# A change to a kernel

A Trainium2 kernel in raw Bass. Each change is traced through the code before it is run; then its result is given, and at the end why.

## The inputs

From the reference program:

~~~python
D_MODEL = 1024
BATCH = 1
SEQ = 512
DEPTH = 2
CHUNK = 64
HEAD_DIM = 64
CONV_WIDTH = 4
ROPE_THETA = 10000.0
EPS = 1e-6
N_BRANCH = 4
LRU_WIDTH = D_MODEL
LRU_BLOCKS = D_MODEL // HEAD_DIM
LRU_BLOCK = LRU_WIDTH // LRU_BLOCKS
LRU_C = 8.0
SSD_WIDTH = D_MODEL
SSD_HEAD_DIM = 64
SSD_HEADS = SSD_WIDTH // SSD_HEAD_DIM
SSD_GROUPS = 2
SSD_STATE = 128
SSD_CONV_CH = SSD_WIDTH + 2 * SSD_GROUPS * SSD_STATE
SWA_HEADS = D_MODEL // HEAD_DIM
SWA_KV_HEADS = 4
SWA_WIDTH = SWA_HEADS * HEAD_DIM
SWA_KV_WIDTH = SWA_KV_HEADS * HEAD_DIM
WINDOW = 128
WINDOW_CHUNKS = WINDOW // CHUNK
DIFF_HEADS = D_MODEL // (2 * HEAD_DIM)
DIFF_WIDTH = DIFF_HEADS * 2 * HEAD_DIM
Q_BLOCK = 128
IN_SIZES = (LRU_WIDTH, LRU_WIDTH,
            SSD_WIDTH, SSD_CONV_CH, SSD_HEADS,
            SWA_WIDTH, SWA_KV_WIDTH, SWA_KV_WIDTH, SWA_WIDTH,
            DIFF_WIDTH, DIFF_WIDTH, DIFF_WIDTH, DIFF_WIDTH,
            N_BRANCH * D_MODEL)
D_IN = sum(IN_SIZES)
~~~

The reference program's inputs, by name, type and shape:

~~~text
x: float32 [1, 512, 1024]
pre_norm_g: float32 [2, 1024]
w_in: float32 [2, 1024, 15376]
b_merge: float32 [2, 4096]
lru_conv_w: float32 [2, 4, 1024]
lru_conv_b: float32 [2, 1024]
lru_w_r: float32 [2, 16, 64, 64]
lru_b_r: float32 [2, 1024]
lru_w_i: float32 [2, 16, 64, 64]
lru_b_i: float32 [2, 1024]
lru_lambda: float32 [2, 1024]
ssd_conv_w: float32 [2, 4, 1536]
ssd_conv_b: float32 [2, 1536]
ssd_dt_bias: float32 [2, 16]
ssd_a_log: float32 [2, 16]
ssd_d: float32 [2, 16]
ssd_norm_g: float32 [2, 1024]
swa_sinks: float32 [2, 16]
diff_lq1: float32 [2, 64]
diff_lk1: float32 [2, 64]
diff_lq2: float32 [2, 64]
diff_lk2: float32 [2, 64]
diff_norm_g: float32 [2, 128]
w_branch: float32 [2, 4, 1024, 1024]
w_out: float32 [2, 1024, 1024]
post_norm_g: float32 [2, 1024]
~~~

## The kernel

This version passes the check below. Parts that the changes do not touch are left out, as marked.

~~~python
import math
from contextlib import ExitStack
import numpy as np
import concourse.bass as bass
from concourse import mybir
F32 = mybir.dt.float32
F16 = mybir.dt.float16
BF16 = mybir.dt.bfloat16
ACT = mybir.ActivationFunctionType
ALU = mybir.AluOpType
AX = mybir.AxisListType.X
P = 128
D = 1024
S = 512
L = 2
KT = D // P
ST = S // P
HD = 64
PW = 256
# ... lines 20 to 31 left out
PANELS = []
for _j in range(4):
    PANELS += [("xa", _j, "in", C_XA + PW * _j), ("ga", _j, "in", C_GA + PW * _j)]
PANELS += [("conv", 8, "in", C_XBC + D), ("conv", 10, "in", C_XBC + D + PW),
           ("kc", 0, "in", C_KC), ("vc", 0, "in", C_VC)]
for _g in range(2):
    PANELS += [("conv", 4 * _g, "in", C_XBC + 2 * _g * PW), ("conv", 4 * _g + 2, "in", C_XBC + (2 * _g + 1) * PW),
               ("z", 2 * _g, "in", C_Z + 2 * _g * PW), ("z", 2 * _g + 1, "in", C_Z + (2 * _g + 1) * PW)]
def _merge(n):
    out = []
    for c in range(4):
        out += [("mg", 4 * n + c, "in", C_MG + n * D + PW * c), ("br", 4 * n + c, "br", PW * c)]
    return out
PANELS += _merge(0)
for _j in range(4):
    PANELS += [("qc", _j, "in", C_QC + PW * _j), ("gc", _j, "in", C_GC + PW * _j)]
PANELS += _merge(1)
for _j in range(4):
    PANELS += [("qd", _j, "in", C_QD + PW * _j), ("vd", _j, "in", C_VD + PW * _j),
               ("kd", _j, "in", C_KD + PW * _j), ("gd", _j, "in", C_GD + PW * _j)]
PANELS += _merge(2) + _merge(3)
PANELS += [("out", c, "out", PW * c) for c in range(4)]
NP = len(PANELS)
SLOT = {(k, i): p for p, (k, i, _, _) in enumerate(PANELS)}
OUT0 = SLOT[("out", 0)]
# ... lines 57 to 60 left out
VECTOR_FREES = {"xa", "conv", "ga", "z", "gc", "gd", "br", "out"}
ROTATED = ("kc", "qc", "qd", "kd")
SSD_SLOT = [16, 17, 18, 19, 21, 22, 23, 24]
SSD_END = {20: 0, 25: 1}
TURN_OF = {SLOT[("conv", _i)] + (2 if _i == 8 else 1): _i for _i in (8, 0, 2, 4, 6)}
SWA0 = SLOT[("qc", 0)] + 3
DIFF0 = SLOT[("qd", 0)] + 5
# ... lines 68 to 78 stand in the diff
        return 8, 14
    if p in SSD_SLOT:
        return 11, 14
    return 8, 12
def splits_in(p):
    if p + 1 >= OUT0:
# ... lines 85 to 90 left out
def dve_frees(tile):
    return sum(freed_by_vector(t) for t in range(tile + 1))
def transposed_before(p):
    return sum(2 for q in range(p - 1) if PANELS[q][0] == "conv" and PANELS[q][1] != 10)
def gate_writes(tile):
    return sum(PANELS[t // 2][0] in ("ga", "z", "gc", "gd", "mg") for t in range(tile))
def gate_user(n):
    t = [t for t in range(2 * NP) if PANELS[t // 2][0] in ("ga", "z", "gc", "gd", "mg")][n]
    return t + 2 if PANELS[t // 2][0] == "mg" else t
def gate_uses(tile):
    return sum(PANELS[t // 2][0] in ("ga", "z", "gc", "gd") for t in range(tile + 1))
def conv_tiles(p):
    return 2 * sum(q < p for q in CONV_SLOTS)
K_ID, K_TRI, K_ONES, K_COS, K_SIN = 0, 128, 256, 384, 896
# ... lines 105 to 109 left out
def program(nc, x, w_in, w_branch, w_out, w_r, w_i, cols_a, cols_b, rows, post_g, consts, out):
    ctx = ExitStack()
    with ctx:
# ... lines 113 to 118 left out
        X = sb("X", [P, 11264])
        Y = sb("Y", [P, 8416])
        stage = sb("stage", [P, NS, KT, PW])
        wsp = sb("wsp", [P, NB, 2, KT, PW], F16)
        G = sb("G", [P, 2, S])
        T = sb("T", [P, 1024])
        K = sb("K", [P, K_KEPT])
# ... lines 126 to 133 left out
        PS = ctx.enter_context(nc.psum_tensor("PS", [P, 8, 512], F32))
        ident, tri, ones = (K[:, a:a + P] for a in (K_ID, K_TRI, K_ONES))
# ... lines 136 to 146 left out
        CT = X[:, 1024:2048].rearrange("p (g s) -> p g s", g=2)
# ... lines 148 to 150 left out
        sE = X[:, 0:1024].rearrange("p (e g n) -> p e g n", e=2, g=4)
        sPT = X[:, 2048:3072].rearrange("p (e g n) -> p e g n", e=2, g=4)
        sy = X[:, 4096:4608].rearrange("p (e u n) -> p e u n", e=2, u=2)
# ... lines 154 to 165 left out
        vC = Y[:, 2048:3072].rearrange("p (c n) -> p c n", c=ST)
        vE = Y[:, 7168:8192].rearrange("p (c n) -> p c n", c=ST)
        qC = [Y[:, 3072 + 1024 * b:4096 + 1024 * b].bitcast(F16).rearrange("p (u c t n) -> p t u c n", u=2, c=8, t=2) for b in range(2)]
        qC_chunks = [Y[:, 3072 + 1024 * b:4096 + 1024 * b].bitcast(F16).rearrange("p (u c n) -> p u c n", u=2, c=8) for b in range(2)]
        gC = [Y[:, 5120 + 1024 * b:6144 + 1024 * b].rearrange("p (u s) -> p u s", u=2) for b in range(2)]
# ... lines 171 to 212 left out
                "eps_set", "tables_in", "first_late"]
        names = ["next_in", "next_late", "stored", "next_turned", "next_cols", "next_hi", "wbd_zero", "wbd_in", "post_in",
                 "load0", "load1", "hi_done", "lo_done", "tile_done", "act_free", "dve_free", "gate_ready",
                 "act_chain", "dve_chain", "pool_chain",
                 "xn_T", "h_hi", "h_lo", "dt_raw", "sp_in", "sp_exp", "dta_ready", "cs_done", "cs_ready", "dec_ready", "lru_par",
                 "conv_first", "lru_gates", "lru_a", "lru_v", "lru_w", "lru_a2", "lru_vv", "lru_ww", "lru_beta", "lru_bw",
# ... lines 219 to 225 stand in the diff
        load = [s["load0"], s["load1"]]
        x_in = [s["x_in0"], s["x_in1"], s["x_in2"], s["x_in3"]]
        def split_part(p, h):
            if p < OUT0:
                return wsp[:, p % NB, h]
            return wo[:, h, :, PW * (p - OUT0):PW * (p - OUT0) + PW]
        def panel_source(p, of_layer):
            kind, i, which, c0 = PANELS[p]
            if which == "in":
                src = w_in[bass.ds(of_layer, 1), :, c0:c0 + PW]
            elif which == "br":
                src = w_branch[bass.ds(of_layer * 4 + i // 4, 1), :, c0:c0 + PW]
            else:
                src = w_out[bass.ds(of_layer, 1), :, c0:c0 + PW]
# ... lines 240 to 250 left out
        def start_tensor(pe, landed, turned):
            pe.wait_ge(landed, 64)
            pe.transpose(PS[:, 4, 0:A_N], rowsA, ident[0:A_N, 0:A_N])
            pe.transpose(PS[:, 5, 0:B_N], rowsB, ident[0:B_N, 0:B_N]).then_inc(turned, 1)
# ... lines 255 to 316 left out
        def _(sp):
# ... lines 318 to 322 left out
            for r, w in enumerate((w_r, w_i)):
                for o in range(2):
                    sp.dma_start(wbd[HD * o:HD * o + HD, :, r, HD * o:HD * o + HD],
                                 w[bass.ds(layer, 1)].rearrange("a (t o) i j -> o i (a t) j", o=2)[o])\
                        .then_inc(s["wbd_in"], 16)
            for p in range(2, NP):
                load_panel(p)
                if p >= 4 and PANELS[p - 4][0] in ROTATED:
# ... lines 331 to 333 left out
                    for t, (own, other) in enumerate(((slice(0, HD), slice(HD, P)), (slice(HD, P), slice(0, HD)))):
# ... lines 335 to 348 left out
            sp.wait_ge(s["y_lo"], 32)
# ... lines 350 to 361 left out
        def _(pe):
            def mm(o, a, b, start, stop):
                return pe.matmul(o, a, b, start=start, stop=stop, skip_group_check=True)
            def wait_bank(tile):
                if tile >= 4:
                    if freed_by_vector(tile - 4):
                        pe.wait_ge(s["dve_free"], dve_frees(tile - 4))
                    else:
                        pe.wait_ge(s["act_free"], act_frees(tile - 4))
            def operand(p):
# ... lines 372 to 374 left out
                if which == "br":
                    n = i // 4
                    if n == 1:
                        pe.wait_ge(s["yb_hi"], 8)
                        pe.wait_ge(s["yb_lo"], 8)
                    else:
                        pe.wait_ge(s["y_lo"], {0: 8, 2: 24, 3: 32}[n])
                    return Y_HI[n % 2], Y_LO[n % 2]
                return Y_HI[0], Y_LO[0]
            def beside(p, step):
# ... lines 385 to 390 stand in the diff
                    middle(p)
            def tile_product(p, u):
                b = p % NB
                tile = 2 * p + u
                hi, lo = operand(p)
                if u == 0 and 0 < p <= OUT0:
# ... lines 397 to 400 left out
                if p >= OUT0:
                    q, half = p - OUT0, slice(S * u, S * u + S)
                    for k in range(KT):
# ... lines 404 to 406 left out
                        mm(bank, a, wo[:, 0, k, half], k == 0, False)
                        mm(bank, a, wo[:, 1, k, half], False, False)
                        last = mm(bank, al, wo[:, 0, k, half], False, k == KT - 1)
                elif PANELS[p][0] in ("z", "vc", "vd"):
                    for h in range(2):
                        q = 2 * u + h
                        o = bank[:, PW * h:PW * h + PW]
                        for k in range(KT):
# ... lines 415 to 417 left out
                            mm(o, a, wsp[:, b, 0, k, :], k == 0, False)
                            mm(o, a, wsp[:, b, 1, k, :], False, False)
                            last = mm(o, al, wsp[:, b, 0, k, :], False, k == KT - 1)
                else:
                    for k in range(KT):
# ... lines 423 to 427 left out
                        mm(bank, wh, hi[:, k, :], k == 0, False)
                        mm(bank, wh, lo[:, k, :], False, False)
                        last = mm(bank, wl, hi[:, k, :], False, k == KT - 1)
                last.then_inc(s["tile_done"], 1)
            def before(p):
                if p in SSD_SLOT:
                    q = SSD_SLOT.index(p)
                    g, c = divmod(q, 4)
                    if q == 0:
                        pe.wait_ge(s["conv_silu"], 8)
                        pe.wait_ge(s["y_lo"], 8)
# ... lines 439 to 441 left out
                    if q == 4:
                        pe.wait_ge(s["yb_hi"], 4)
                        pe.wait_ge(s["yb_lo"], 4)
                    pe.wait_ge(s["xt_read"], transposed_before(p))
                    mm(PS[:, 4, 0:P], BT[:, g, c * P:c * P + P], CT[:, g, c * P:c * P + P], True, True)
                    pe.wait_ge(s["ssd_tri"], 2 * q + 2)
                    for h in range(2):
                        for part16 in range(2):
# ... lines 450 to 455 stand in the diff
                        j, i = divmod(n, 4)
                        if n == 0:
                            pe.wait_ge(s["yb_hi"], 8)
# ... lines 459 to 466 stand in the diff
                                q = qC_chunks[j % 2][:, u, 2 * i + c, :]
                                o = PS[:, 4 + 2 * e, P * (2 * c + u):P * (2 * c + u) + P]
                                if c:
                                    mm(o, q, kC[:, j % 2, j // 2, both], True, False)
                                    last = mm(o, q, kloC[:, j % 2, j // 2, both], False, True)
                                    continue
                                mm(o[:, 0:HD], q, kC[:, j % 2, j // 2, own], True, False)
                                mm(o[:, 0:HD], q, kloC[:, j % 2, j // 2, own], False, True)
                                if i:
                                    mm(o[:, HD:P], q, kC[:, j % 2, j // 2, prev], True, False)
                                    mm(o[:, HD:P], q, kloC[:, j % 2, j // 2, prev], False, True)
                                else:
                                    mm(o[:, HD:P], maskQ, maskK[:, 0:HD], True, True)
                        last.then_inc(s["sw_s"], 1)
                if DIFF0 <= p < DIFF0 + 16:
                    for e in range(2):
# ... lines 483 to 486 left out
                        if n == 0:
                            pe.wait_ge(s["sw_y"], 16)
# ... lines 489 to 494 left out
                        for t in range(2):
                            o = PS[:, 4 + 2 * e + t, 0:(i + 1) * P]
                            q, keys = qD[h2 % 2][:, t, u, i * P:i * P + P], slice(0, (i + 1) * P)
                            mm(o, q, kD[h2 % 2][:, t, u, keys], True, False)
                            mm(o, q, kloD[h2 % 2][:, t, u, keys], False, False)
                            last = mm(o[:, i * P + HD:i * P + P], maskQ, maskK[:, P + HD:PW], False, True)
                        last.then_inc(s["df_s"], 1)
            def between(p):
                if p == 0:
                    for q in range(ST):
                        for k in range(KT):
                            o = PS[:, 4, 16 * q:16 * q + 16]
                            mm(o, hT[:, 0, k, q * P:q * P + P], dtws[:, 0, k, :], k == 0, False)
                            mm(o, hT[:, 0, k, q * P:q * P + P], dtws[:, 1, k, :], False, False)
                            last = mm(o, hT[:, 1, k, q * P:q * P + P], dtws[:, 0, k, :], False, k == KT - 1)
                    last.then_inc(s["dt_raw"], 1)
                if p == 1:
                    pe.wait_ge(s["dta_ready"], 1)
                    d = dta.rearrange("p c j -> p (c j)")
                    mm(PS[:, 5, 0:64], tri, d, True, True)
                    mm(PS[:, 6, 0:64], ones, d, True, True).then_inc(s["cs_done"], 1)
                if p in SSD_SLOT:
                    q = SSD_SLOT.index(p)
                    g, c = divmod(q, 4)
                    pe.wait_ge(s["ssd_mt"], q + 1)
                    pe.wait_ge(s["ssd_x"], q + 1)
                    for j in range(8):
                        mm(PS[:, 4, HD * j:HD * j + HD], est[:, j, :], xdt[:, j, :], True, True)
                    if c > 0:
                        pe.wait_ge(s["ssd_st"], 3 * g + c)
                        last = mm(PS[:, 6, :], CT[:, g, c * P:c * P + P], state.rearrange("p j n -> p (j n)"), True, True)
# ... lines 526 to 538 stand in the diff
                        pe.wait_ge(s["df_a"], n + 1)
# ... lines 540 to 545 stand in the diff
                        t = 2 * PANELS[p - 1][1] + u
                        if t == 0:
                            pe.wait_ge(s["wbd_in"], 64)
                            pe.wait_ge(s["dec_ready"], 1)
                        if t >= 2:
                            pe.wait_ge(s["lru_w"], t - 1)
                            pe.wait_ge(s["lru_v"], t - 1)
                        pe.wait_ge(s["dve_free"], dve_frees(2 * SLOT[("xa", t // 2)] + u))
                        mm(PS[:, 4 + 2 * u, :], wbd[:, t, 0, :], cbuf[:, u, :], True, True)
                        mm(PS[:, 5 + 2 * u, :], wbd[:, t, 1, :], cbuf[:, u, :], True, True).then_inc(s["lru_gates"], 1)
            def middle(p):
                if p in TURN_OF:
                    i = TURN_OF[p]
                    for u in range(2):
                        n = [8, 0, 2, 4, 6].index(i) * 2 + u
                        pe.wait_ge(s["conv_silu"], conv_tiles(SLOT[("conv", i)]) - 8 + 1 + u)
                        if n == 0:
                            pe.wait_ge(s["y_lo"], 8)
# ... lines 564 to 568 left out
                        for q in range(ST):
                            last = pe.transpose(PS[:, 5 + 2 * u, q * P:q * P + P], src[:, q * P:q * P + P], ident)
                        last.then_inc(s["xt_done"], 1)
                if p in SSD_END:
                    g = SSD_END[p]
                    pe.wait_ge(s["ssd_norm"], g + 1)
                    pe.wait_ge(s["ssd_y"], 4 * g + 4)
                    for t in range(4):
# ... lines 577 to 595 stand in the diff
                        h2, u, i = n // 8, (n // 4) % 2, n % 4
                        pe.wait_ge(s["df_Tr"], n + 1)
                        for b in range(i + 1):
                            last = mm(PS[:, 5 + 2 * e, 0:P], dPT[:, e, P * b:P * b + P], vD[h2 % 2][:, b, P * u:P * u + P],
                                      b == 0, b == i)
                        last.then_inc(s["df_o"], 1)
                if p in DIFF_END:
                    h2 = DIFF_END[p]
                    pe.wait_ge(s["df_n"], h2 + 1)
                    for u in range(2):
                        if p < DIFF0 + 16:
                            pe.wait_ge(s["df_Tr"], 2 * (p - DIFF0) + 1 + u)
                        for i in range(4):
                            last = pe.transpose(PS[:, 4 + 2 * u, P * i:P * i + P], dO[:, 4 * u + i, :], ident)
                        last.then_inc(s["df_nT"], 1)
            for k in range(KT):
                for q in range(ST):
                    last = pe.transpose(PS[:, k, q * P:q * P + P], Mseq[:, q, k * P:k * P + P], ident)
                last.then_inc(s["xn_T"], 1)
# ... lines 615 to 621 left out
        def _(act):
# ... lines 623 to 636 left out
            def copy(o, i, scale=1.0):
                return act.activation(o, i, ACT.Copy, scale=scale)
            def evacuate(p, u):
# ... lines 640 to 643 left out
                if kind in ("ga", "z", "gc", "gd", "mg"):
                    n = gate_writes(tile)
                    if n >= 2:
                        act.wait_ge(s["dve_free"], dve_frees(gate_user(n - 2)))
# ... lines 648 to 665 left out
                elif kind in ROTATED:
# ... lines 667 to 669 left out
                    if kind == "qd" and i == 0:
                        act.wait_ge(s["y_lo"], 24)
                    copy(rraw[:, u, :], bank, IWS if kind in ("kc", "kd") else IWS / 8).then_inc(s["act_free"], 1)
                elif kind in ("vc", "vd"):
                    if kind == "vd" and i >= 2:
                        act.wait_ge(s["df_o"], 8 * (i - 1))
                    dst = vC if kind == "vc" else vD[i % 2]
                    copy(dst[:, 2 * u:2 * u + 2, :].rearrange("p c n -> p (c n)"), bank, IWS).then_inc(s["act_free"], 1)
# ... lines 678 to 683 stand in the diff
                    act.wait_ge(s["lru_par"], 1)
                    for u in range(2):
                        t = 2 * j + u
                        act.wait_ge(s["lru_gates"], t + 1)
                        link(act.activation(rbuf[:, u, :], PS[:, 4 + 2 * u], ACT.Tanh, scale=0.5, bias=halfA[:, A_BR + t:A_BR + t + 1]))
                        act.activation(abuf[:, u, :], rbuf[:, u, :], ACT.Exp, scale=nsp4[:, t:t + 1], bias=nsp4[:, t:t + 1])\
# ... lines 690 to 696 left out
                if p > 0 and PANELS[p - 1][0] == "conv":
                    for u in range(2):
                        n = conv_tiles(p - 1) + u
                        act.wait_ge(s["dve_free"], dve_frees(2 * (p - 1) + u))
# ... lines 701 to 712 left out
                    act.wait_ge(s["ssd_y"], 4 * g + 4)
                    for c in range(ST):
                        link(act.activation(est.rearrange("p j l -> p (j l)")[:, 0:S], z[g][:, c, :], ACT.Square,
                                            accum_out=gss[:, c:c + 1]))
                    act.activation(gss, gss, ACT.Sqrt, scale=1.0 / (512 * P * P), bias=eps).then_inc(s["ssd_ss"], 1)
                if SWA0 <= p < SWA0 + 8:
# ... lines 719 to 726 stand in the diff
                        act.activation(sd[:, e], sd[:, e], ACT.Exp).then_inc(s["sw_e"], 1)
                if DIFF0 <= p < DIFF0 + 16:
                    for e in range(2):
                        n = 2 * (p - DIFF0) + e
                        nk = (n % 4 + 1) * P
                        act.wait_ge(s["df_m"], n + 1)
# ... lines 733 to 740 left out
            def between(p):
                if p > 0 and PANELS[p - 1][0] == "ga":
# ... lines 743 to 745 left out
                    for u in range(2):
                        t = 2 * j + u
                        act.wait_ge(s["lru_y"], t + 1)
                        copy(Y_HI[0][:, t, :], hbuf[:, u, :]).then_inc(s["y_hi"], 1)
# ... lines 750 to 753 left out
                    act.wait_ge(s["lam_e"], 1)
                    act.activation(lsum, lsum, ACT.Exp).then_inc(s["lam_e"], 1)
                if p == 1:
                    act.wait_ge(s["cs_done"], 1)
                    act.wait_ge(s["cs_ready"], 1)
                    act.activation(ecs.rearrange("p c j -> p (c j)"), PS[:, 5, 0:64], ACT.Exp)
# ... lines 760 to 771 stand in the diff
                        nk = (n % 4 + 1) * P
                        act.wait_ge(s["df_T"], n + 1)
                        if n >= 2:
                            act.wait_ge(s["df_o"], n - 1)
                        copy(dPT[:, e, 0:nk], PS[:, 4 + 2 * e, 0:nk]).then_inc(s["df_Tr"], 1)
            def middle(p):
                if p - 1 in DIFF_END:
                    h2 = DIFF_END[p - 1]
                    for u in range(2):
                        act.wait_ge(s["df_y"], 2 * h2 + u + 1)
                        if h2 == 0 and u == 0:
                            act.wait_ge(s["tile_done"], 2 * (SLOT[("br", 7)] + 1))
                        copy(Y_HI[1][:, 2 * h2 + u, :], dy[:, u, :]).then_inc(s["y_hi"], 1)
                if p in TURN_OF:
                    i = TURN_OF[p]
                    for u in range(2):
# ... lines 788 to 790 left out
                        if i == 8:
                            copy(Bseq[:, :, P * u:P * u + P], src).then_inc(s["xt_read"], 1)
                        else:
                            t = (i + u) % 4
                            copy(xs[i // 4][:, :, P * t:P * t + P], src, 0.5).then_inc(s["xt_read"], 1)
                if p in SSD_END:
                    g = SSD_END[p]
                    for t in range(4):
                        f = 4 * g + t
                        act.wait_ge(s["ssd_T"], f + 1)
                        copy(Y_HI[1][:, f, :], PS[:, 4 + t, :], colB[:, B_NG + f:B_NG + f + 1]).then_inc(s["yb_hi"], 1)
                if p in DIFF_END:
                    act.wait_ge(s["df_nT"], 2 * DIFF_END[p] + 2)
                if DIFF0 <= p < DIFF0 + 16:
                    for e in range(2):
                        n = 2 * (p - DIFF0) + e
                        act.wait_ge(s["df_o"], n + 1)
                        copy(dO[:, n % 8, :], PS[:, 5 + 2 * e, 0:P])
# ... lines 809 to 812 left out
                if p > 0 and PANELS[p - 1][0] in ROTATED:
                    kind, i = PANELS[p - 1][0:2]
                    dst = {"kc": kC, "qc": qC[i % 2], "qd": qD[i % 2], "kd": kD[i % 2]}[kind]
                    if kind == "qc" and i >= 2:
                        act.wait_ge(s["sw_s"], 4 * (i - 1))
                    if kind in ("qd", "kd") and i >= 2:
                        act.wait_ge(s["df_s"], 8 * (i - 1))
                    if kind == "qc" and i == 0:
                        act.wait_ge(s["ssd_out"], 8)
                    act.wait_ge(s["rope_done"], rope_index(p - 1) + 1)
# ... lines 823 to 831 stand in the diff
                            act.wait_ge(s["tile_done"], 2 * (SLOT[("br", 3)] + 1))
                        copy(Y_HI[0][:, 2 * j:2 * j + 2, i * P:i * P + P], sy[:, e]).then_inc(s["y_hi"], 1)
                if PANELS[p][0] == "br" and PANELS[p][1] >= 12:
                    i = PANELS[p][1] - 12
                    for u in range(2):
                        act.wait_ge(s["m_acc"], 16 + 2 * i + u + 1)
                        if i == 0 and u == 0:
                            act.wait_ge(s["tile_done"], 2 * (SLOT[("br", 11)] + 1))
                        copy(Y_HI[0][:, 2 * i + u, :], M[:, 2 * i + u, :], 1.0 / P).then_inc(s["m_hi"], 1)
            for k in range(KT):
# ... lines 842 to 847 stand in the diff
                evacuate(p, 0)
                between(p)
                middle(p)
                evacuate(p, 1)
                after(p)
                if p >= OUT0:
# ... lines 854 to 862 left out
        def _(dve):
# ... lines 864 to 868 left out
            def stt(o, a, c, b, op0, op1):
                return dve.scalar_tensor_tensor(out=o, in0=a, scalar=c, in1=b, op0=op0, op1=op1)
            def tt(o, a, b, op):
                return dve.tensor_tensor(o, a, b, op)
            def split_lo(n):
                p = LOADS[n]
                dve.wait_ge(s["hi_done"], n)
                stt(split_part(p, 1), stage[:, n % NS], WS, split_part(p, 0), ALU.mult, ALU.subtract).then_inc(s["lo_done"], 1)
            def convolve(u, bank, taps, col, step):
                for k in (2, 1):
                    link(stt(cbuf[:, u, 3 - k:S], bank[:, 0:S - 3 + k], taps[:, col + step * k:col + step * k + 1], cbuf[:, u, 3 - k:S],
                             ALU.mult, ALU.add))
                stt(cbuf[:, u, 3:S], bank[:, 0:S - 3], taps[:, col:col + 1], cbuf[:, u, 3:S], ALU.mult, ALU.add).then_inc(s["dve_free"], 1)
            def evacuate(p, u):
                kind, i, _, _ = PANELS[p]
                tile = 2 * p + u
                bank = PS[:, tile % 4]
                if kind in ("ga", "z", "gc", "gd"):
                    dve.wait_ge(s["gate_ready"], gate_uses(tile))
                    if kind == "ga":
                        dst, g, b = gbuf[:, u, :], G[:, u], bank
                    elif kind == "z":
                        dst = z[i // 2][:, 2 * u:2 * u + 2, PW * (i % 2):PW * (i % 2) + PW]
                        g, b = G[:, u].rearrange("p (c n) -> p c n", c=2), bank.rearrange("p (c n) -> p c n", c=2)
                    else:
                        dst, g, b = (gC if kind == "gc" else gD)[i % 2][:, u, :], G[:, u], bank
                    stt(dst, g, 1.0, b, ALU.add, ALU.mult).then_inc(s["dve_free"], 1)
                elif kind in ("xa", "conv"):
                    dve.wait_ge(s["conv_first"], conv_tiles(p) + u + 1)
                    if kind == "xa":
                        convolve(u, bank, tapsA, 2 * i + u, 8)
                    else:
                        convolve(u, bank, tapsB, i + u, 12)
                    dve.wait_ge(s["dve_free"], dve_frees(tile))
                elif kind == "br":
# ... lines 904 to 912 left out
                    stt(dst, G[:, u], 1.0, bank, ALU.add, ALU.mult).then_inc(s["dve_free"], 1)
# ... lines 914 to 922 left out
            def softplus():
# ... lines 924 to 934 left out
                for k in (11, 9, 7, 5, 3):
                    link(stt(t, t, 1.0 / k, q, ALU.add, ALU.mult))
                link(stt(t, t, 1.0, u, ALU.add, ALU.mult))
                link(stt(sp_, t, 2.0, rl, ALU.mult, ALU.add))
                return sp_
            def scores_in(p):
                if SWA0 <= p < SWA0 + 8:
                    for e in range(2):
                        n = 2 * (p - SWA0) + e
# ... lines 944 to 946 left out
                        dve.wait_ge(s["sw_s"], n + 1)
# ... lines 948 to 951 left out
                        dve.tensor_scalar(m, m, -1.0, None, ALU.mult).then_inc(s["sw_m"], 1)
# ... lines 953 to 958 left out
            def before(p):
                if p > 0 and PANELS[p - 1][0] == "ga":
                    j = PANELS[p - 1][1]
                    for u in range(2):
                        t = 2 * j + u
                        dve.wait_ge(s["lru_a2"], t + 1)
                        stt(vbuf[:, u, :], rbuf[:, u, :], 1.0, vbuf[:, u, :], ALU.add, ALU.mult).then_inc(s["lru_vv"], 1)
                        dve.wait_ge(s["lru_w"], t + 1)
                        stt(wbuf[:, u, :], wbuf[:, u, :], 1.0, cbuf[:, u, :], ALU.add, ALU.mult).then_inc(s["lru_ww"], 1)
                    dve.wait_ge(s["lru_ww"], 2 * j + 2)
                if p > 0 and PANELS[p - 1][0] == "conv":
                    i = PANELS[p - 1][1]
                    for u in range(2):
                        n = conv_tiles(p - 1) + u - 8
                        dve.wait_ge(s["conv_tanh"], n + 1)
                        if i >= 8:
                            dst = (BT if i == 8 else CT)[:, u, :]
                            link(stt(dst, rbuf[:, u, :], 1.0, cbuf[:, u, :], ALU.add, ALU.mult))
                            dve.tensor_scalar(dst, dst, 0.5, None, ALU.mult).then_inc(s["conv_silu"], 1)
                        else:
                            if n >= 6:
                                dve.wait_ge(s["xt_done"], n - 3)
                            stt(wbuf[:, u, :], rbuf[:, u, :], 1.0, cbuf[:, u, :], ALU.add, ALU.mult).then_inc(s["conv_silu"], 1)
# ... lines 982 to 993 left out
                if SWA0 <= p < SWA0 + 8:
                    for e in range(2):
                        n = 2 * (p - SWA0) + e
                        dve.wait_ge(s["sw_e"], n + 1)
                        link(tt(srin[:, e], ssum[:, e], sd[:, e], ALU.add))
                        link(dve.reciprocal(srin[:, e], srin[:, e]))
                        tt(sE[:, e], sE[:, e], srin[:, e].unsqueeze(2).to_broadcast([P, 4, P]), ALU.mult)\
                            .then_inc(s["sw_n"], 1)
                if DIFF0 <= p < DIFF0 + 16:
                    for e in range(2):
                        n = 2 * (p - DIFF0) + e
                        nk = (n % 4 + 1) * P
                        dve.wait_ge(s["df_e"], n + 1)
                        link(dve.reciprocal(drin[:, e], dsum[:, e]))
                        link(tt(drin[:, e, 1:2], drin[:, e, 1:2], nlam, ALU.mult))
                        if n >= 2:
                            dve.wait_ge(s["df_T"], n - 1)
                        link(dve.tensor_scalar(dA[:, e, 0:nk], dE[:, e, 0, 0:nk], drin[:, e, 0:1], None, ALU.mult))
                        stt(dA[:, e, 0:nk], dE[:, e, 1, 0:nk], drin[:, e, 1:2], dA[:, e, 0:nk], ALU.mult, ALU.add).then_inc(s["df_a"], 1)
            def between(p):
                if p > 0 and PANELS[p - 1][0] == "ga":
                    j = PANELS[p - 1][1]
                    for u in range(2):
                        t = 2 * j + u
                        dve.wait_ge(s["lru_bw"], t + 1)
                        if t >= 2:
                            dve.wait_ge(s["y_lo"], t - 1)
                        link(dve.tensor_tensor_scan(hbuf[:, u, :], abuf[:, u, :], wbuf[:, u, :], 0.0, ALU.mult, ALU.add))
                        stt(hbuf[:, u, :], hbuf[:, u, :], 1.0 / 256, gbuf[:, u, :], ALU.mult, ALU.mult).then_inc(s["lru_y"], 1)
# ... lines 1023 to 1027 left out
                if p == 0:
# ... lines 1029 to 1031 left out
                    link(stt(spw[:, 0, 0:64].rearrange("p (c j) -> p c j", c=ST), PS[:, 4, 0:64].rearrange("p (c j) -> p c j", c=ST),
# ... lines 1033 to 1036 left out
                    stt(dta, dtv, -1.0, ea.unsqueeze(1).to_broadcast([P, ST, 16]), ALU.mult, ALU.mult).then_inc(s["dta_ready"], 1)
# ... lines 1038 to 1049 left out
                    link(stt(ng2, colB[:, B_DG:B_DG + 1], 1.0 / P, rowp[:, R_LI + 1:R_LI + 2], ALU.mult, ALU.mult))
                    for t in range(2):
                        own = slice(HD * t, HD * t + HD)
# ... lines 1053 to 1062 left out
                if p in SSD_SLOT:
                    q = SSD_SLOT.index(p)
                    g, c = divmod(q, 4)
# ... lines 1066 to 1069 left out
                    elif c < 3:
                        link(tt(state, state, cdec[:, c, 8 * g:8 * g + 8].unsqueeze(2).to_broadcast([P, 8, HD]), ALU.mult))
                        tt(state.rearrange("p j n -> p (j n)"), state.rearrange("p j n -> p (j n)"), PS[:, 5, :], ALU.add)\
                            .then_inc(s["ssd_st"], 1)
                    if c > 0:
                        tt(inter[:, :, :], PS[:, 6, :].rearrange("p (j n) -> p j n", j=8),
                           ecs[:, c, 8 * g:8 * g + 8].unsqueeze(2).to_broadcast([P, 8, HD]), ALU.mult)
                    tt(yf, yf, PS[:, 4, :], ALU.add).then_inc(s["ssd_read"], 1)
                    dve.wait_ge(s["ssd_read"], q + 1)
# ... lines 1079 to 1090 stand in the diff
                    for t in range(4):
                        f = 4 * g + t
# ... lines 1093 to 1106 stand in the diff
                    for u in range(2):
                        dve.wait_ge(s["df_nT"], 2 * h2 + u + 1)
                        if h2 > 0:
                            dve.wait_ge(s["y_lo"], 24 + 2 * h2 - 1 + u)
                        stt(dy[:, u, :], PS[:, 4 + 2 * u, :], ng2, gD[h2 % 2][:, u, :], ALU.mult, ALU.mult).then_inc(s["df_y"], 1)
                if p > 0 and PANELS[p - 1][0] in ROTATED:
                    n = rope_index(p - 1)
                    dve.wait_ge(s["rope_sin"], n + 1)
                    tt(rcos, rcos, rswap, ALU.add).then_inc(s["rope_done"], 1)
            def after(p):
                if PANELS[p][0] == "br" and PANELS[p][1] >= 12:
                    i = PANELS[p][1] - 12
                    for u in range(2):
                        dve.wait_ge(s["m_hi"], 2 * i + u + 1)
                        stt(Y_LO[0][:, 2 * i + u, :], M[:, 2 * i + u, :], 1.0 / P, Y_HI[0][:, 2 * i + u, :], ALU.mult, ALU.subtract)\
                            .then_inc(s["m_lo"], 1)
            for k in range(KT):
                dve.wait_ge(s["h_hi"], k + 1)
                stt(hT[:, 1, k, :], PS[:, k, :], colA[:, A_G + k:A_G + k + 1], hT[:, 0, k, :], ALU.mult, ALU.subtract)\
                    .then_inc(s["h_lo"], 1)
            for p in range(NP):
                scores_in(p)
                attention = DIFF0 <= p < DIFF0 + 16 or SWA0 <= p < SWA0 + 8
                if not attention:
                    for n in splits_in(p):
                        split_lo(n)
                before(p)
                if attention:
                    for n in splits_in(p):
                        split_lo(n)
                evacuate(p, 0)
                between(p)
                middle(p)
                evacuate(p, 1)
                after(p)
                if p >= OUT0:
                    q = p - OUT0
                    dve.wait_ge(s["out_sq"], 2 * q + 2)
                    tt(ss[:, q:q + 1], part[:, q, 0:1], part[:, q, 1:2], ALU.add).then_inc(s["fin_sum"], 1)
# ... lines 1146 to 1149 left out
                    for u in range(2):
                        stt(Mseq[:, q, S * u:S * u + S], PS[:, (2 * p + u) % 4], rin[:, q:q + 1], pg[:, S * u:S * u + S],
                            ALU.mult, ALU.mult).then_inc(s["dve_free"], 1)
                    dve.wait_ge(s["dve_free"], dve_frees(2 * p + 1))
# ... lines 1154 to 1160 left out
        def _(pool):
# ... lines 1162 to 1169 left out
            def triangle(q):
                g, c = divmod(q, 4)
# ... lines 1172 to 1180 left out
            def rotated_lo(p):
# ... lines 1182 to 1187 left out
                for t in range(2):
                    own = slice(HD * t, HD * t + HD)
# ... lines 1190 to 1193 left out
            for p in range(NP):
                if p > 0 and PANELS[p - 1][0] == "ga":
# ... lines 1196 to 1201 left out
                    for u in range(2):
                        t = 2 * j + u
                        pool.wait_ge(s["y_hi"], t + 1)
                        tt(Y_LO[0][:, t, :], hbuf[:, u, :], Y_HI[0][:, t, :], ALU.subtract).then_inc(s["y_lo"], 1)
                if p in SSD_SLOT:
                    q = SSD_SLOT.index(p)
                    g, c = divmod(q, 4)
# ... lines 1209 to 1216 left out
                    def head(v):
                        return v.unsqueeze(2).to_broadcast([P, 8, HD])
# ... lines 1219 to 1230 left out
                if p == SWA0 - 1:
                    pool.wait_ge(s["ssd_T"], 8)
                    pool.wait_ge(s["act_free"], act_frees(2 * SLOT[("vc", 0)] + 1))
                    pool.tensor_copy(vE[0:HD], vC[0:HD]).then_inc(s["sw_vE"], 1)
                    pool.wait_ge(s["sw_vE"], 1)
                    pool.tensor_copy(vE[HD:P, 1:ST], vC[HD:P, 0:ST - 1]).then_inc(s["sw_vE"], 1)
# ... lines 1237 to 1245 stand in the diff
                           ALU.subtract).then_inc(s["y_lo"], 1)
                if p - 1 in DIFF_END:
                    h2 = DIFF_END[p - 1]
                    for u in range(2):
                        pool.wait_ge(s["y_hi"], 24 + 2 * h2 + u + 1)
                        tt(Y_LO[1][:, 2 * h2 + u, :], dy[:, u, :], Y_HI[1][:, 2 * h2 + u, :], ALU.subtract).then_inc(s["y_lo"], 1)
                if PANELS[p][0] == "br" and PANELS[p][1] >= 4:
                    i = PANELS[p][1]
                    for u in range(2):
                        pool.wait_ge(s["dve_free"], dve_frees(2 * p + u))
# ... lines 1256 to 1265 left out
def by_chunks(kind, v):
    return v.rearrange("p u (c n) -> p u c n", n=HD) if kind == "qc" else v
def rope_index(p):
    return sum(PANELS[q][0] in ROTATED for q in range(p))
def shape_constants():
# ... lines 1271 to 1276 left out
    inv = (1.0 / (np.float32(10000.0) ** (np.arange(0, HD, 2, dtype=np.float32) / HD))).astype(np.float32)
    ang = (np.arange(S, dtype=np.float32)[None, :] * inv[i % 32][:, None]).astype(np.float32)
    k[:, K_COS:K_COS + S] = np.cos(ang)
    k[:, K_SIN:K_SIN + S] = np.sin(ang) * np.where(i % HD < 32, -1, 1)[:, None]
    for b in (0, HD):
        k[b, K_ML:K_ML + HD] = 1
        k[b + 1, K_ML + HD:K_ML + P] = 1
        k[b, K_MR:K_MR + HD] = NEG
# ... lines 1285 to 1311 left out
~~~

## The check

Each version is built for the chip and then run in the instruction-level simulator with its race detector on. The run must end, and the outputs must be finite and agree with the reference within bounds. A version can fail by a data race, a semaphore race, a deadlock, NaN or inf, wrong values, a read of memory that it has not written, or a refusal by the build. The simulator fills memory that was never written with NaN and refuses most reads of bytes that still belong to an earlier tile.

## Change 1, to the kernel above

~~~diff
--- before.py
+++ after.py
@@ -68,11 +68,10 @@
 DIFF_END = {DIFF0 + 4 * h + 4: h for h in range(4)}
 CONV_SLOTS = [p for p in range(NP) if PANELS[p][0] in ("xa", "conv")]
 GATES_AT = 2
+LOCAL_OUT_AT = 8
 def product_steps(p):
     if DIFF0 <= p < DIFF0 + 16:
         return 12, 15
-    if SWA0 <= p < SWA0 + 8:
-        return 11, 14
     if PANELS[p][0] == "ga":
         return 8, 15
     if p in SSD_END:
@@ -219,7 +218,7 @@
                  "lru_y", "y_hi", "y_lo", "conv_tanh", "conv_silu", "xt_done", "xt_read",
                  "rope_dma", "rope_sin", "rope_done", "rope_hi", "rope_lo", "rope_stack",
                  "ssd_tri", "ssd_x", "ssd_g", "ssd_exp", "ssd_mt", "ssd_y", "ssd_read", "ssd_out", "ssd_st", "ssd_ss", "ssd_norm", "ssd_T",
-                 "yb_hi", "yb_lo", "sw_vE", "sw_s", "sw_m", "sw_e", "sw_n", "sw_T", "sw_Ta", "sw_Tv", "sw_o", "sw_y",
+                 "yb_hi", "yb_lo", "sw_vE", "sw_s", "sw_m", "sw_e", "sw_n", "sw_T", "sw_Ta", "sw_o", "sw_y",
                  "lam_e", "df_s", "df_m", "df_e", "df_a", "df_T", "df_Tr", "df_o", "df_or", "df_sq", "df_n", "df_nT", "df_y",
                  "m_acc", "m_hi", "m_lo", "out_sq", "fin_sum", "fin_ss", "x_new", "pre_ss", "dta16_ready"]
         s = {n: ctx.enter_context(nc.semaphore(n)) for n in kept + names}
@@ -385,6 +384,8 @@
                 between_at, middle_at = product_steps(p)
                 if step == GATES_AT:
                     gates(p)
+                if step == LOCAL_OUT_AT:
+                    local_out(p)
                 if step == between_at:
                     between(p)
                 if step == middle_at:
@@ -450,6 +451,15 @@
                             last = mm(PS[:, 5 + h, :], strict16, dtri[:, part16, 4 * h:4 * h + 4, :].rearrange("p j l -> p (j l)"),
                                       part16 == 0, part16 == 1)
                     last.then_inc(s["ssd_g"], 1)
+                if SWA0 < p <= SWA0 + 8:
+                    for e in range(2):
+                        n = 2 * (p - 1 - SWA0) + e
+                        pe.wait_ge(s["sw_n"], n + 1)
+                        if n >= 2:
+                            pe.wait_ge(s["sw_y"], n - 1)
+                        for g in range(4):
+                            last = pe.transpose(PS[:, 5 + 2 * e, P * g:P * g + P], sE[:, e, g, :], ident)
+                        last.then_inc(s["sw_T"], 1)
                 if SWA0 <= p < SWA0 + 8:
                     for e in range(2):
                         n = 2 * (p - SWA0) + e
@@ -459,8 +469,6 @@
                             pe.wait_ge(s["yb_lo"], 8)
                         if i == 0:
                             pe.wait_ge(s["rope_stack"], stacked_after(1 + j))
-                        if n >= 2:
-                            pe.wait_ge(s["sw_y"], n - 1)
                         own, prev, both = (slice(i * P, i * P + HD), slice(i * P - HD, i * P), slice(i * P, i * P + P))
                         for c in range(2):
                             for u in range(2):
@@ -526,13 +534,6 @@
                     if c < 3:
                         last = mm(PS[:, 5, :], Bseq[:, c, g * P:g * P + P], xw.rearrange("p j n -> p (j n)"), True, True)
                     last.then_inc(s["ssd_out"], 1)
-                if SWA0 <= p < SWA0 + 8:
-                    for e in range(2):
-                        n = 2 * (p - SWA0) + e
-                        pe.wait_ge(s["sw_n"], n + 1)
-                        for g in range(4):
-                            last = pe.transpose(PS[:, 5 + 2 * e, P * g:P * g + P], sE[:, e, g, :], ident)
-                        last.then_inc(s["sw_T"], 1)
                 if DIFF0 <= p < DIFF0 + 16:
                     for e in range(2):
                         n = 2 * (p - DIFF0) + e
@@ -540,6 +541,20 @@
                         for b in range(n % 4 + 1):
                             last = pe.transpose(PS[:, 4 + 2 * e, P * b:P * b + P], dA[:, e, P * b:P * b + P], ident)
                         last.then_inc(s["df_T"], 1)
+            def local_out(p):
+                if SWA0 < p <= SWA0 + 8:
+                    for e in range(2):
+                        n = 2 * (p - 1 - SWA0) + e
+                        j, i = divmod(n, 4)
+                        if n == 0:
+                            pe.wait_ge(s["sw_vE"], 3)
+                        pe.wait_ge(s["sw_Ta"], n + 1)
+                        for c in range(2):
+                            keys = (vC if c else vE)[:, i, HD * j:HD * j + HD]
+                            for t in range(2):
+                                o = PS[HD * t:HD * t + HD, 5 + 2 * e, 0:PW].rearrange("p (u n) -> p u n", u=2)[:, :, HD * c:HD * c + HD]
+                                last = mm(o, keys, sPT[:, e, 2 * c:2 * c + 2, HD * t:HD * t + HD], True, True)
+                        last.then_inc(s["sw_o"], 1)
             def gates(p):
                 if p > 0 and PANELS[p - 1][0] == "ga":
                     for u in range(2):
@@ -577,19 +592,6 @@
                         for c in range(ST):
                             last = pe.transpose(PS[:, 4 + t, c * P:c * P + P], z[g][:, c, t * P:t * P + P], ident)
                         last.then_inc(s["ssd_T"], 1)
-                if SWA0 <= p < SWA0 + 8:
-                    for e in range(2):
-                        n = 2 * (p - SWA0) + e
-                        j, i = divmod(n, 4)
-                        if n == 0:
-                            pe.wait_ge(s["sw_vE"], 3)
-                        pe.wait_ge(s["sw_Tv" if e else "sw_Ta"], n // 2 + 1)
-                        for c in range(2):
-                            keys = (vC if c else vE)[:, i, HD * j:HD * j + HD]
-                            for t in range(2):
-                                o = PS[HD * t:HD * t + HD, 4 + 2 * e, 0:PW].rearrange("p (u n) -> p u n", u=2)[:, :, HD * c:HD * c + HD]
-                                last = mm(o, keys, sPT[:, e, 2 * c:2 * c + 2, HD * t:HD * t + HD], True, True)
-                        last.then_inc(s["sw_o"], 1)
                 if DIFF0 <= p < DIFF0 + 16:
                     for e in range(2):
                         n = 2 * (p - DIFF0) + e
@@ -678,6 +680,14 @@
                 elif kind == "out":
                     square = 3072 + S * (2 * i + u)
                     act.activation(Y[:, square:square + S], bank, ACT.Square, accum_out=part[:, i, u:u + 1]).then_inc(s["out_sq"], 1)
+            def local_turned(p):
+                if SWA0 < p <= SWA0 + 8:
+                    for e in range(2):
+                        n = 2 * (p - 1 - SWA0) + e
+                        act.wait_ge(s["sw_T"], n + 1)
+                        if n >= 2:
+                            act.wait_ge(s["sw_o"], n - 1)
+                        copy(sPT[:, e].rearrange("p g n -> p (g n)"), PS[:, 5 + 2 * e, :]).then_inc(s["sw_Ta"], 1)
             def before(p):
                 if p > 0 and PANELS[p - 1][0] == "ga":
                     j = PANELS[p - 1][1]
@@ -719,8 +729,6 @@
                     for e in range(2):
                         n = 2 * (p - SWA0) + e
                         act.wait_ge(s["sw_m"], n + 1)
-                        if n >= 2:
-                            act.wait_ge(s["sw_T"], n - 1)
                         for g in range(4):
                             act.activation(sE[:, e, g, :], PS[:, 4 + 2 * e, P * g:P * g + P],
                                            ACT.Exp, bias=sm[:, e, g:g + 1], accum_out=ssum[:, e, g:g + 1])
@@ -760,12 +768,6 @@
                     link(act.activation(cdec.rearrange("p c j -> p (c j)"), PS[:, 6, 0:64], ACT.Exp))
                     act.activation(dend.rearrange("p c j -> p (c j)"), dend.rearrange("p c j -> p (c j)"), ACT.Exp)\
                         .then_inc(s["dec_ready"], 1)
-                if SWA0 <= p < SWA0 + 8:
-                    n = 2 * (p - SWA0)
-                    act.wait_ge(s["sw_T"], n + 1)
-                    if n >= 2:
-                        act.wait_ge(s["sw_o"], n - 1)
-                    copy(sPT[:, 0].rearrange("p g n -> p (g n)"), PS[:, 5, :]).then_inc(s["sw_Ta"], 1)
                 if DIFF0 <= p < DIFF0 + 16:
                     for e in range(2):
                         n = 2 * (p - DIFF0) + e
@@ -823,9 +825,9 @@
                     for t in range(2):
                         copy(dst[HD * t:HD * t + HD, t], by_chunks(kind, rcos[HD * t:HD * t + HD])).then_inc(s["rope_hi"], 1)
             def after(p):
-                if SWA0 <= p < SWA0 + 8:
-                    for e in range(2):
-                        n = 2 * (p - SWA0) + e
+                if SWA0 < p <= SWA0 + 8:
+                    for e in range(2):
+                        n = 2 * (p - 1 - SWA0) + e
                         j, i = divmod(n, 4)
                         act.wait_ge(s["sw_y"], n + 1)
                         if n == 0:
@@ -842,6 +844,7 @@
                 act.wait_ge(s["xn_T"], k + 1)
                 copy(hT[:, 0, k, :], PS[:, k, :], colA[:, A_G + k:A_G + k + 1]).then_inc(s["h_hi"], 1)
             for p in range(NP):
+                local_turned(p)
                 for n in splits_in(p):
                     split_hi(n)
                 before(p)
@@ -1079,12 +1082,6 @@
                     if c > 0:
                         link(tt(yf, yf, inter[:, :, :].rearrange("p j n -> p (j n)"), ALU.add))
                     tt(z[g][:, c, :], z[g][:, c, :], yf, ALU.mult).then_inc(s["ssd_y"], 1)
-                if SWA0 <= p < SWA0 + 8:
-                    n = 2 * (p - SWA0) + 1
-                    dve.wait_ge(s["sw_T"], n + 1)
-                    if n >= 2:
-                        dve.wait_ge(s["sw_o"], n - 1)
-                    dve.tensor_copy(sPT[:, 1].rearrange("p g n -> p (g n)"), PS[:, 7, :]).then_inc(s["sw_Tv"], 1)
             def middle(p):
                 if p in SSD_END:
                     g = SSD_END[p]
@@ -1093,14 +1090,14 @@
                         dve.wait_ge(s["yb_hi"], f + 1)
                         stt(Y_LO[1][:, f, :], PS[:, 4 + t, :], colB[:, B_NG + f:B_NG + f + 1], Y_HI[1][:, f, :], ALU.mult, ALU.subtract)\
                             .then_inc(s["yb_lo"], 1)
-                if SWA0 <= p < SWA0 + 8:
-                    for e in range(2):
-                        n = 2 * (p - SWA0) + e
+                if SWA0 < p <= SWA0 + 8:
+                    for e in range(2):
+                        n = 2 * (p - 1 - SWA0) + e
                         j, i = divmod(n, 4)
                         dve.wait_ge(s["sw_o"], n + 1)
                         if n >= 2:
                             dve.wait_ge(s["y_lo"], 8 + n - 1)
-                        stt(sy[:, e], PS[:, 4 + 2 * e, 0:PW].rearrange("p (u n) -> p u n", u=2), 1.0 / P,
+                        stt(sy[:, e], PS[:, 5 + 2 * e, 0:PW].rearrange("p (u n) -> p u n", u=2), 1.0 / P,
                             gC[j % 2][:, :, i * P:i * P + P], ALU.mult, ALU.mult).then_inc(s["sw_y"], 1)
                 if p in DIFF_END:
                     h2 = DIFF_END[p]
@@ -1237,9 +1234,9 @@
                     pool.wait_ge(s["sw_vE"], 2)
                     pool.tensor_copy(vE[HD:P, 0], vC[HD:P, 0]).then_inc(s["sw_vE"], 1)
                     pool.wait_ge(s["sw_vE"], 3)
-                if SWA0 <= p < SWA0 + 8:
-                    for e in range(2):
-                        n = 2 * (p - SWA0) + e
+                if SWA0 < p <= SWA0 + 8:
+                    for e in range(2):
+                        n = 2 * (p - 1 - SWA0) + e
                         j, i = divmod(n, 4)
                         pool.wait_ge(s["y_hi"], 8 + n + 1)
                         tt(Y_LO[0][:, 2 * j:2 * j + 2, i * P:i * P + P], sy[:, e], Y_HI[0][:, 2 * j:2 * j + 2, i * P:i * P + P],
~~~

### Trace

1. The hunks, in order.
- Constants: adds LOCAL_OUT_AT = 8 and drops the 11, 14 steps of the local attention panels.
- Semaphores: sw_Tv goes, and sw_Ta now counts both e.
- PE: `beside` calls local_out. The transposes of sE into banks 5 and 7 move to `before` of the next panel, with a sw_y wait. The scores lose their sw_y wait. The value product moves to local_out and from bank 4+2e to 5+2e.
- ACT: local_turned copies both banks to sPT at panel start. The sw_T wait before Exp goes. The y_hi copy moves one panel later.
- DVE: the copy to sPT[:, 1] goes. The sy product moves one panel later and reads bank 5+2e and gC[j % 2].
- Pool: the y_lo subtraction moves one panel later.

2. Slots by hand. xa/ga take 0..7, conv/kc/vc 8..11, the two groups 12..19 and merge 0 20..27. Then come qc0 28, gc0 29, qc1 30, gc1 31, qc2 32, gc2 33, qc3 34, gc3 35 and merge 1 36..43. SWA0 = 31. Scores run at p = 31..38 and the deferred half at 32..39. Deferred p = 32 has n = 0, 1; p = 33 has n = 2, 3; p = 39 has n = 14, 15.

3. Can scores overwrite banks 4 and 6 while they are still read? At p = 32 the PE first passes `pe.wait_ge(s["sw_n"], n + 1)` for n = 0 and 1. DVE raises sw_n after `sw_e`, which follows the Exps reading those banks, and its own maxima precede `sw_m`. The output product no longer uses these banks, so the lost sw_y wait has nothing left to guard there.

4. Banks 5 and 7. At p = 33, n = 2 the transposes wait sw_y >= 1, so sy has read the n = 0 output in bank 5. ACT copies after sw_T >= 3, and the value product overwrites bank 5 only after sw_Ta >= 3. DVE reads it after sw_o >= 3. At p = 39, n = 15 the waits are sw_y >= 14, sw_T >= 16, sw_Ta >= 16 and sw_o >= 16. All are reachable.

5. Does the Exp at p = 32 overwrite sE before its transpose has read it? ACT waits sw_m >= 3, which DVE raises after sw_s >= 3. The PE issues these scores after both transposes, and the Trainium skill's TensorE page states that MATMULs complete in program order. The removed sw_T wait is covered. In addition, local_turned(32) itself waits sw_T >= 1 and then 2.

6. sPT: the ACT copy of n waits sw_o >= n - 1, so the product of n - 2 is finished. For n = 2 this is 1, raised in local_out(32). The removed DVE writer is replaced by the e = 1 trip of local_turned, and no printed reader of sw_Tv remains.

7. Is there a cycle? At p = 33, PE `before` needs sw_n 4 from DVE before(32), and sw_y 2 from DVE middle(32). That middle needs sw_o 2 from PE step 8 of p = 32, hence sw_Ta 2 from ACT at the start of p = 32 and sw_T 2 from PE before(32). Each points backwards. ACT after(32) gives y_hi from sw_y 1, 2. Pool at p = 32 gives y_lo 9, 10, which DVE middle(33) needs. At p = 39 the last y_lo is 24, ready for qd0's wait at p = 44. No cycle shows.

8. Operands: the transposes are four 128-column pieces in one 2 KiB bank. The value output keeps its shape and partitions; only its bank changes. vC and vE still stand at p = 39, since nothing writes their bytes again before p = 49.

9. Does gC still hold the right panel when sy reads it? There are two buffers. DVE evacuates gc with `(gC if kind == "gc" else gD)[i % 2][:, u, :]`: gc0 fills gC[0] at p = 29, gc1 fills gC[1] at p = 31, gc2 fills gC[0] at p = 33 and gc3 fills gC[1] at p = 35. Before the change, n = 2, 3 (j = 0) were read in middle(32), ahead of gc2.

10. Now n = 2, 3 are read in middle(33). The DVE loop is `evacuate(p, 0)`, `between(p)`, `middle(p)`, `evacuate(p, 1)`. evacuate(33, 0) stores the u = 0 half of gc2 into gC[0][:, 0, :], all 512 columns. middle(33) then evaluates `gC[j % 2][:, :, i * P:i * P + P]` with j = 0, i = 2 and 3, that is columns 256..511 of both halves. The u = 1 half is still gc0; the u = 0 half is gc2. So sy for rows u = 0, queries 256..511, takes the gate of the wrong heads.

11. The same at p = 35: evacuate(35, 0) puts gc3 in gC[1][:, 0, :], then n = 6, 7 (j = 1, i = 2, 3) read it. For j = 2, n = 10, 11 are read at p = 37, and for j = 3, n = 14, 15 at p = 39, after which no gc panel comes. So half of the late queries of two out of four head groups are wrong, in both layers, carried by Y_HI[0] and Y_LO[0] into branch 2.

12. Could this be reported as a race first? The gc2 store raises dve_free, and no printed DVE wait on it stands before the read. sw_o >= 3 and y_lo >= 9 do not depend on that store. The Trainium skill's VectorE page says a same-engine read after write is not made safe by DRAIN. However, panel 32 is rotated, and lines 1023 to 1027, which stand in `between(33)`, are left out; a linked instruction there would order it. Those lines decide it and are not guessed at.

13. Weighing. The PSUM, sE and sPT hand-overs close, and the waits make progress. The gate buffer does not: in program order gc2 and gc3 replace half of a gate one step before its last two reads, on every schedule. The values are finite gate values of other heads, so a mismatch beyond the bounds is expected. A data race on the same bytes is the second possibility. The forecast is wrong values.

Verdict before the run: it gives wrong values (chance of passing: 3 in 100).

### Result

The version failed with a data race.

~~~text
RaceCondition: Single-core race (core 0)
READ(Y) without proper synchronization with prior op WRITE(Y) which is DVE instruction #346, but this READ is only synchronized with DVE instructions through #343.
Prior Instruction I-9036 : DVE TensorScalarPtr wait:S[gate_ready]>=21 out=[dt.float32@Y_set+5120:[[8416, 128], [1, 512]]] in=[dt.float32@G_set:[[1024, 128], [1, 512]], 1, dt.float32@PS_set+1024:[[4096, 128], [1, 512]]] op0=AluOpType.add reverse0=False op1=AluOpType.mult reverse1=False apply_transpose=False is_tensor_scalar_addr=False is_scalar_tensor_tensor=True is_tensor_tensor_scan=False negate_second_output=False  update:S[dve_free]++1
Current Instruction I-9039 : DVE TensorScalarPtr wait:S[y_lo]>=9 out=[dt.float32@X_set+4096:[[11264, 128], [1, 256]]] in=[dt.float32@PS_set+2560:[[4096, 128], [1, 256]], 0.0078125, dt.float32@Y_set+5376:[[8416, 128], [512, 2], [1, 128]]] op0=AluOpType.mult reverse0=False op1=AluOpType.mult reverse1=False apply_transpose=False is_tensor_scalar_addr=False is_scalar_tensor_tensor=True is_tensor_tensor_scan=False negate_second_output=False  update:S[sw_y]++1
~~~

## Trying a fix

Steps 9, 10 and 12 found it: the write at Y+5120 is gc2's u = 0 half entering gC[0] at p = 33; the read at Y+5376, under `y_lo` >= 9, is sy for n = 2. A repair must place that read before evacuate(p, 0); waiting for #346 would only fix the wrong gate in place.

~~~diff
--- before.py
+++ after.py
@@ -941,4 +941,15 @@
                 link(stt(sp_, t, 2.0, rl, ALU.mult, ALU.add))
                 return sp_
+            def local_gated(p):
+                if SWA0 < p <= SWA0 + 8:
+                    for e in range(2):
+                        n = 2 * (p - 1 - SWA0) + e
+                        j, i = divmod(n, 4)
+                        dve.wait_ge(s["sw_o"], n + 1)
+                        if n >= 2:
+                            dve.wait_ge(s["y_lo"], 8 + n - 1)
+                        stt(sy[:, e], PS[:, 5 + 2 * e, 0:PW].rearrange("p (u n) -> p u n", u=2), 1.0 / P,
+                            gC[j % 2][:, :, i * P:i * P + P], ALU.mult, ALU.mult).then_inc(s["sw_y"], 1)
+                    dve.wait_ge(s["sw_y"], 2 * (p - SWA0))
             def scores_in(p):
                 if SWA0 <= p < SWA0 + 8:
@@ -1091,13 +1102,4 @@
                         stt(Y_LO[1][:, f, :], PS[:, 4 + t, :], colB[:, B_NG + f:B_NG + f + 1], Y_HI[1][:, f, :], ALU.mult, ALU.subtract)\
                             .then_inc(s["yb_lo"], 1)
-                if SWA0 < p <= SWA0 + 8:
-                    for e in range(2):
-                        n = 2 * (p - 1 - SWA0) + e
-                        j, i = divmod(n, 4)
-                        dve.wait_ge(s["sw_o"], n + 1)
-                        if n >= 2:
-                            dve.wait_ge(s["y_lo"], 8 + n - 1)
-                        stt(sy[:, e], PS[:, 5 + 2 * e, 0:PW].rearrange("p (u n) -> p u n", u=2), 1.0 / P,
-                            gC[j % 2][:, :, i * P:i * P + P], ALU.mult, ALU.mult).then_inc(s["sw_y"], 1)
                 if p in DIFF_END:
                     h2 = DIFF_END[p]
@@ -1132,4 +1134,5 @@
                     for n in splits_in(p):
                         split_lo(n)
+                local_gated(p)
                 evacuate(p, 0)
                 between(p)
~~~

The reads of n = 2, 3 and n = 6, 7 now precede the stores of gc2 and gc3, and the `sw_y` wait orders those stores after them. The new risk is a deadlock: DVE waits for `sw_o` before evacuate(p, 0). PE step 8 needs only transposes, `sw_Ta` from the panel's start and banks released earlier, so progress is likely. Left-out lines that place the steps remain the doubt, with a hidden second fault. Chance of passing: 82 in 100.

The patched version passed the check.

The run confirms that nothing else stopped this version; it was not run on a chip. The patch cures the fault: each `sy` product reads its own gate. The `sw_y` wait was not tested alone. It stands in eight panels, while only p = 33 and 35 overwrite a gate just read. `evacuate(p, 0)` now waits for `sy`. The forecast's "PE step 8 needs only" omits `sw_vE` for n = 0. Its "A repair must place that read before evacuate(p, 0)" is too strong: a third gC buffer, given the room, would also keep gc2's store off the gate that is still read.

## Why change 1 failed

The rule is the checker's: DVE program order alone does not order a read after a write.

Before the change, n = 2 and 3 were read in `middle(32)`, a panel before gc2's store, and each gate had been stored two panels before its first read.

A chip would be harmed (not run): a completed store supplies another head group's gate, and the Trainium skill's VectorE page says DRAIN does not make a same-engine read after write safe.

The trace in hindsight. Steps 9 to 11 reached the cause, and step 12 even named the reported bytes and the missing `dve_free` wait. The error lies in step 13's ranking: "A data race on the same bytes is the second possibility." The check compares outputs after a run, whereas the race detector objects at the read itself, and change 1 supplies no ordering for that read. For the same reason step 13's "on every schedule" goes too far: as the detector counts, the read may find either gate. Step 11's "half of the late queries" is also wrong: the u = 0 rows of all late queries are exposed, as step 10 has it.

The printed code pointed to a race. The gate branch ends in `.then_inc(s["dve_free"], 1)` with no wait behind it, while the `xa`/`conv` branch follows its last store with `dve.wait_ge(s["dve_free"], dve_frees(tile))`. Step 12 cited the page's same-engine rule and rightly left lines 1023 to 1027 open, since they are not printed; the message shows that they did not order the read behind the store.

The patched version removes the wrong-head operand of steps 10 and 11, for gc2 and gc3 alike.

To carry over. When a read of a double-buffered tile moves one panel later, place it against the next store into that buffer. If it lands behind a store on the same DVE queue with no completion wait or explicit drain between them, forecast the race ahead of the wrong values.
